# A change to a kernel

A Trainium2 kernel in Tile for eight cores. Each change is traced through the code before it is run; then its result is given, and at the end why.

## The inputs

From the reference program:

~~~python
D_MODEL = 2048
BATCH = 1
SEQ = 256
DEPTH = 2
N_MIXERS = 2
N_HGRN_LAYERS = (DEPTH + N_MIXERS - 1) // N_MIXERS
N_NSA_LAYERS = DEPTH // N_MIXERS
RMS_EPS = 1e-6
HGRN_HEAD_DIM = 128
HGRN_HEADS = D_MODEL // HGRN_HEAD_DIM
HGRN_WIDTH = HGRN_HEADS * HGRN_HEAD_DIM
HGRN_CHUNK = 64
NSA_HEAD_DIM = 128
NSA_HEADS = D_MODEL // NSA_HEAD_DIM
NSA_KV_GROUPS = 4
NSA_HPG = NSA_HEADS // NSA_KV_GROUPS
NSA_WIDTH = NSA_HEADS * NSA_HEAD_DIM
NSA_KV_WIDTH = NSA_KV_GROUPS * NSA_HEAD_DIM
N_BRANCH = 3
CMP_BLOCK = 32
CMP_STRIDE = 16
SEL_BLOCK = 64
N_SELECT = 16
WINDOW = 512
PHI_HIDDEN = 128
Q_BLOCK = 32
NSA_PROJ_SIZES = (NSA_WIDTH,) + (NSA_KV_WIDTH,) * 6 + (NSA_HEADS * N_BRANCH, NSA_WIDTH)
NSA_PROJ = sum(NSA_PROJ_SIZES)
NUM_BUCKETS = 32
MAX_DISTANCE = 128
NEG_INF = -1e30
FORCE_SCORE = 1e9
kernel_name = "hybrid_hgrn2_nsa_interleaved"
_first_inputs = setup_float32
_narrow_inputs = setup_float32
~~~

The reference program's inputs, by name, type and shape, before any split over the cores:

~~~text
x: bfloat16 [1, 256, 2048]
norm_gains: bfloat16 [2, 2048]
final_gain: bfloat16 [2048]
rel_bias: bfloat16 [32, 16]
hgrn_lb: bfloat16 [3, 2048]
hgrn_w_in: bfloat16 [1, 2048, 8192]
hgrn_head_gain: bfloat16 [1, 128]
hgrn_w_out: bfloat16 [1, 2048, 2048]
nsa_w_in: bfloat16 [1, 2048, 7216]
nsa_pe_k: bfloat16 [1, 32, 128]
nsa_pe_v: bfloat16 [1, 32, 128]
nsa_phi_k_w1: bfloat16 [1, 4096, 128]
nsa_phi_k_b1: bfloat16 [1, 128]
nsa_phi_k_w2: bfloat16 [1, 128, 128]
nsa_phi_v_w1: bfloat16 [1, 4096, 128]
nsa_phi_v_b1: bfloat16 [1, 128]
nsa_phi_v_w2: bfloat16 [1, 128, 128]
nsa_w_out: bfloat16 [1, 2048, 2048]
~~~

## The kernel

This version passes the check below.

~~~python
import math
from contextlib import ExitStack
import ml_dtypes
import numpy as np
import concourse.bass as bass
from concourse import mybir
BF = mybir.dt.bfloat16
F32 = mybir.dt.float32
I32 = mybir.dt.int32
ALU = mybir.AluOpType
ACTF = mybir.ActivationFunctionType
AX = mybir.AxisListType
ET = mybir.EngineType
GROUPS = [list(range(8))]
ALL = ("core_a", "core_b", "hbm")
NEG = -1e30
def input_shard_spec():
    return {
        "hgrn_w_out": (None, None, ALL),
        "nsa_w_out": (None, None, ALL),
    }
def _bucket(d):
    d = np.maximum(d, 0)
    f = np.maximum(d, 1).astype(np.float32) / np.float32(16)
    large = 16 + (np.log(f).astype(np.float32) / np.float32(math.log(8.0)) * np.float32(16)).astype(np.int32)
    large = np.minimum(large, 31)
    return np.where(d < 16, d, large)
def _onehot():
    oh = np.zeros((33, 512), dtype=np.float32)
    d = 255 - np.arange(512)
    b = _bucket(d)
    for w in range(512):
        oh[b[w] if d[w] >= 0 else 32, w] = 1.0
    return oh.astype(ml_dtypes.bfloat16)
def _consts():
    p = np.arange(128)[:, None]
    f = np.arange(128)[None, :]
    c = np.concatenate([p == f, p <= f, p + f == 127], axis=1).astype(np.float32)
    return c.astype(ml_dtypes.bfloat16)
def kernel(tc, ins, outs):
    nc = tc.nc
    out = outs[0]
    V, S, G, T, SY = nc.vector, nc.scalar, nc.gpsimd, nc.tensor, nc.sync
    x_d = ins["x"][0]
    wi1 = ins["hgrn_w_in"][0]
    wo1 = ins["hgrn_w_out"][0]
    wi2 = ins["nsa_w_in"][0]
    wo2 = ins["nsa_w_out"][0]
    ohd = nc.inline_tensor(_onehot(), name="konehot")
    kcd = nc.inline_tensor(_consts(), name="kconst")
    skew = nc.dram_tensor("skew", [2, 512], BF)
    def sync_dep(a, b, why):
        tc.add_manual_dep(
            a.ins, b.ins.name, mybir.DependencyInfo(mybir.DependencyClass.Sync, mybir.DependencyReason.DATA), reason=why
        )
    with ExitStack() as es:
        cp = es.enter_context(tc.tile_pool(name="consts", bufs=1))
        wk = es.enter_context(tc.tile_pool(name="work", bufs=1))
        ps = es.enter_context(tc.psum_pool(name="ps", bufs=8))
        es.enter_context(tc.manual_schedule(engines={ET.PE, ET.DVE, ET.Activation, ET.SP}))
        def pt(dtype=F32):
            return ps.tile([128, 512 if dtype == F32 else 1024], dtype, tag="b", name="pb")
        def wt(shape, dtype, name, tag=None, bufs=None):
            if tag is None:
                return wk.tile(shape, dtype, name=name)
            return wk.tile(shape, dtype, tag=tag, bufs=bufs, name=name)
        def w8(name):
            return wt([128, 16, 256], BF, name, "w8", 7)
        kc = cp.tile([128, 384], BF, name="kc")
        ident = kc[:, 0:128]
        tri = kc[:, 128:256]
        flip = kc[:, 256:384]
        xr = wt([128, 2, 2048], BF, "xr", "xx", 2)
        rowsA = cp.tile([16, 128], BF, name="rowsA")
        rowsL = cp.tile([32, 128], BF, name="rowsL")
        V.memset(rowsL[:], 0.0)
        x3 = x_d.rearrange("(i p) c -> p i c", p=128)
        SY.dma_start(out=kc[:, 0:128], in_=kcd[:, 0:128])
        for c in range(4):
            S.dma_start(out=xr[:, :, c * 512 : (c + 1) * 512], in_=x3[:, :, c * 512 : (c + 1) * 512])
        S.preload_act_table_set("natural_log_exp_and_others")
        SY.dma_start(out=rowsA[:], in_=ins["norm_gains"][0, :].rearrange("(a b) -> a b", b=128))
        pid = SY.partition_id()
        SY.dma_start(
            out=rowsL[0:6, :], in_=ins["hgrn_lb"][:, bass.ds(pid * 256, 256)].rearrange("j (a b) -> j a b", b=128)
        )
        def kp(ap):
            return ap.rearrange("(k p) c -> p k c", p=128)
        def load_rows(t, src, c0, n, a, b):
            return SY.dma_start(out=t[:, a:b, :], in_=kp(src[a * 128 : b * 128, bass.ds(c0, n)]))
        def load_cols(t, src, c0, n, chunks):
            step = 16 // chunks
            res = []
            for kk in range(0, 16, step):
                res.append(
                    SY.dma_start(
                        out=t[:, kk : kk + step, :], in_=kp(src[kk * 128 : (kk + step) * 128, bass.ds(c0, n)])
                    )
                )
            return res
        w1 = {}
        for n, blk in (("f", 1), ("q", 0), ("v", 2), ("z", 3)):
            w1[n] = w8("w1" + n)
            if n == "f":
                load_cols(w1[n], wi1, pid * 256 + blk * 2048, 256, 4)
                SY.dma_start(out=kc[:, 128:384], in_=kcd[:, 128:384])
            else:
                load_cols(w1[n], wi1, pid * 256 + blk * 2048, 256, 4)
        wo1t = w8("wo1t")
        for kk in (0, 8):
            SY.dma_start(out=wo1t[:, kk : kk + 8, :], in_=kp(wo1[kk * 128 : (kk + 8) * 128, :]))
        wkv = w8("wkv")
        load_cols(wkv, wi2, pid * 256 + 3072, 256, 2)
        wq2 = w8("wq2")
        wc = wt([128, 16, 128], BF, "wc")
        load_rows(wc, wi2, pid * 128 + 2048, 128, 0, 8)
        ph2 = cp.tile([128, 2, 128], BF, name="ph2")
        SY.dma_start(out=ph2[:, 0, :], in_=ins["nsa_phi_k_w2"][0])
        SY.dma_start(out=ph2[:, 1, :], in_=ins["nsa_phi_v_w2"][0])
        zero = cp.tile([128, 512], BF, name="zero")
        V.memset(zero[:], 0.0)
        onesf = cp.tile([128, 128], F32, name="onesf")
        V.memset(onesf[:], 1.0)
        epst = cp.tile([128, 1], F32, name="epst")
        V.memset(epst[:], 1e-6)
        onesn = cp.tile([128, 128], BF, name="onesn")
        V.memset(onesn[:], 1.0 / 128.0)
        oneb = cp.tile([128, 1], BF, name="oneb")
        V.memset(oneb[:], 1.0)
        ones8 = cp.tile([8, 128], BF, name="ones8")
        V.memset(ones8[:], 1.0)
        vpid = V.partition_id()
        vpar = V.snap(vpid % 2)
        vq4 = V.snap(vpid // 4)
        vq2 = V.snap(vpid // 2)
        identf = cp.tile([128, 128], F32, name="identf")
        G.tensor_copy(identf[:], ident)
        mask_i = cp.tile([128, 384], I32, name="mask_i")
        G.memset(mask_i[:, 128:256], 1)
        for o in (0, 256):
            G.tensor_copy(mask_i[:, o : o + 128], tri)
        kk_t = cp.tile([128, 4, 640], BF, name="kkt")
        G.memset(kk_t[:], 0.0)
        sct = cp.tile([128, 2, 384], BF, name="sct")
        G.memset(sct[:], 0.0)
        def warm(n):
            pw = pt()
            for _ in range(n):
                T.matmul(pw[:], zero[:, 0:128], zero[:], start=True, stop=True)
        warm(5)
        chp = pt(BF)
        T.transpose(chp[:, 0:16], rowsA[:], ident[0:16, 0:16])
        g0 = cp.tile([128, 16], F32, name="g0")
        V.tensor_copy(g0[:], chp[:, 0:16])
        ssq8 = cp.tile([128, 2, 4], F32, name="ssq8")
        junk = wt([128, 512], BF, "junk")
        def squares(cs):
            for c in cs:
                for i in range(2):
                    S.activation(
                        junk[:], xr[:, i, c * 512 : (c + 1) * 512], ACTF.Square, accum_out=ssq8[:, i, c : c + 1]
                    )
        squares(range(4))
        xT = wt([128, 16, 256], BF, "xT", "xx", 2)
        def xsrc(k):
            return xT[:, k, :]
        def mmT(p, w, c0, src, ks, first, last):
            for k in ks:
                T.matmul(p[:, 0:256], w[:, k, c0 : c0 + 128], src(k), start=(k == first), stop=(k == last))
        def xtrans(kk):
            p = pt(BF)
            pv = p[:].rearrange("p (k t) -> p k t", k=4)
            for k in range(4):
                for i in range(2):
                    T.transpose(
                        pv[:, k, i * 128 : (i + 1) * 128], xr[:, i, (kk + k) * 128 : (kk + k + 1) * 128], ident
                    )
            return pv
        def xevac(kk, pv, between=(None,) * 4):
            for k in range(4):
                V.tensor_scalar(xT[:, kk + k, :], pv[:, k, :], g0[:, kk + k : kk + k + 1], None, ALU.mult)
                if between[k] is not None:
                    between[k]()
        def rstd_from(ss, n, name):
            r = cp.tile([128, n], F32, name="rstd" + name)
            S.activation(r[:], ss, ACTF.Ln, scale=1.0 / 2048.0, bias=epst[:])
            S.activation(r[:], r[:], ACTF.Exp, scale=-0.5)
            return r
        pf = [pt(), pt()]
        def fproj(kk, js=(0, 1)):
            for j in js:
                mmT(pf[j], w1["f"], j * 128, xsrc, range(kk, kk + 4), 0, 15)
        tv = [xtrans(kk) for kk in (0, 4, 8, 12)]
        chp2 = pt(BF)
        T.transpose(chp2[:, 0:32], rowsL[:], ident[0:32, 0:32])
        lraw = cp.tile([128, 3, 2], F32, name="lraw")
        lbm = cp.tile([128, 2], F32, name="lbm")
        lbe = cp.tile([128, 3, 2], F32, name="lbe")
        lbs = cp.tile([128, 2], F32, name="lbs")
        lb = cp.tile([128, 2], F32, name="lb")
        oml = cp.tile([128, 2], F32, name="oml")
        noml = cp.tile([128, 2], F32, name="noml")
        def lb_sub():
            V.tensor_tensor(lbe[:], lraw[:], lbm[:].unsqueeze(1).to_broadcast([128, 3, 2]), ALU.subtract)
            S.activation(lbe[:], lbe[:], ACTF.Exp)
        xevac(0, tv[0])
        xevac(4, tv[1], (None, None, None, lambda: V.tensor_copy(lraw[:], chp2[:, 0:6].rearrange("p (j h) -> p j h", j=3))))
        xevac(8, tv[2], (
            lambda: V.tensor_tensor(lbm[:], lraw[:, 0, :], lraw[:, 1, :], ALU.max),
            lambda: V.tensor_tensor(lbm[:], lbm[:], lraw[:, 2, :], ALU.max),
            lb_sub, None,
        ))
        xevac(12, tv[3])
        for kk in (0, 4, 8, 12):
            fproj(kk)
        ssq = cp.tile([128, 2], F32, name="ssq")
        V.tensor_reduce(ssq[:], ssq8[:], AX.X, ALU.add)
        rstd1 = rstd_from(ssq[:], 2, "1")
        V.tensor_tensor(lbs[:], lbe[:, 0, :], lbe[:, 1, :], ALU.add)
        V.tensor_tensor(lbs[:], lbs[:], lbe[:, 2, :], ALU.add)
        V.reciprocal(lbs[:], lbs[:])
        dg = wt([128, 2, 128], F32, "dg")
        for i in range(2):
            V.tensor_scalar(dg[:, i, :], identf[:], rstd1[:, i : i + 1], None, ALU.mult)
        prb = pt()
        T.matmul(prb[:, 0:256], onesf[:], dg[:].rearrange("p i t -> p (i t)"), start=True, stop=True)
        rb1 = cp.tile([128, 256], F32, name="rb1")
        fp = wt([128, 2, 256], F32, "fp")
        fa = wt([128, 2, 256], F32, "fa")
        fb = wt([128, 2, 256], F32, "fb")
        for h in range(2):
            S.activation(fp[:, h, :], pf[h][:, 0:256], ACTF.Copy)
        for h in range(2):
            V.tensor_tensor(fp[:, h, :], fp[:, h, :], prb[:, 0:256], ALU.mult)
            V.tensor_scalar(fp[:, h, :], fp[:, h, :], -40.0, None, ALU.max)
            if h == 0:
                V.tensor_tensor(lb[:], lbe[:, 0, :], lbs[:], ALU.mult)
                V.tensor_scalar(oml[:], lb[:], -1.0, 1.0, ALU.mult, ALU.add)
                V.tensor_scalar(noml[:], lb[:], -1.0, None, ALU.add)
            S.activation(fp[:, h, :], fp[:, h, :], ACTF.Exp, scale=-1.0)
            S.activation(fb[:, h, :], fp[:, h, :], ACTF.Ln, bias=1.0)
            S.activation(fa[:, h, :], fp[:, h, :], ACTF.Ln, scale=lb[:, h : h + 1], bias=1.0)
        S.activation(rb1[:], prb[:, 0:256], ACTF.Copy)
        gpid = G.partition_id()
        rowsB = cp.tile([128, 128], BF, name="rowsB")
        G.memset(rowsB[:], 0.0)
        tab = cp.tile([64, 2], BF, name="tab")
        G.memset(tab[:], NEG)
        G.dma_start(out=rowsB[0:1, :], in_=ins["hgrn_head_gain"][0:1, :])
        G.dma_start(
            out=rowsB[1:3, :], in_=ins["norm_gains"][1, bass.ds(gpid * 256, 256)].rearrange("(a b) -> a b", b=128)
        )
        G.dma_start(out=tab[0:32, :], in_=ins["rel_bias"][:, bass.ds(gpid * 2, 2)])
        onehot = cp.tile([33, 512], BF, name="onehot")
        G.dma_start(out=onehot[:], in_=ohd[:, :])
        G.dma_start(out=rowsB[3:4, :], in_=ins["nsa_phi_k_b1"][0:1, :])
        G.dma_start(out=rowsB[4:5, :], in_=ins["nsa_phi_v_b1"][0:1, :])
        G.dma_start(out=rowsB[32:64, :], in_=ins["nsa_pe_k"][0])
        G.dma_start(out=rowsB[64:96, :], in_=ins["nsa_pe_v"][0])
        xs = cp.tile([128, 2, 256], BF, name="xs")
        G.tensor_copy(xs[:], xr[:, :, bass.ds(G.snap(gpid * 256), 256)])
        perm = cp.tile([128, 2, 2, 128], BF, name="perm")
        G.memset(perm[:], 0.0)
        for e in range(2):
            for hh in range(2):
                G.tensor_copy(perm[:, e, hh, 64 * hh : 64 * hh + 64], ident[:, e:128:2])
        kT = wt([128, 2, 256], BF, "kT")
        bb = wt([128, 2, 256], F32, "bb")
        b6 = bb[:].rearrange("p h (u i c) -> p h u i c", c=32, i=4)
        d1 = wt([128, 2, 256], F32, "d1")
        ee = cp.tile([128, 2, 48], F32, name="ee")
        eb = cp.tile([128, 2, 48], BF, name="eb")
        xk = wt([128, 2, 256], BF, "xk")
        xq = wt([128, 2, 256], F32, "xq")
        xqs = wt([128, 2, 256], F32, "xqs")
        qd = wt([128, 2, 256], BF, "qd")
        qr = wt([128, 2, 128], BF, "qr")
        G.memset(ee[:], 0.0)
        def gate_a(h):
            V.tensor_tensor_scan(bb[:, h, :], fa[:, h, :], fb[:, h, :], 0.0, ALU.add, ALU.subtract)
            V.tensor_tensor(
                d1[:, h, :].rearrange("p (n c) -> p n c", c=32), bb[:, h, :].rearrange("p (n c) -> p n c", c=32),
                bb[:, h, 15:256:32].unsqueeze(2).to_broadcast([128, 8, 32]), ALU.subtract,
            )
            V.tensor_scalar(d1[:, h, :], d1[:, h, :], -80.0, 80.0, ALU.max, ALU.min)
            e4 = ee[:, h, 0:40].rearrange("p (u i j) -> p u i j", u=2, i=5)
            mids = b6[:, h, :, :, 15]
            for i in range(1, 4):
                G.tensor_tensor(
                    e4[:, :, i, 0:i], mids[:, :, i : i + 1].to_broadcast([128, 2, i]), mids[:, :, 0:i], ALU.subtract
                )
            G.tensor_tensor(
                e4[:, 0, 4, :], bb[:, h, 127:128].to_broadcast([128, 4]), mids[:, 0, :], ALU.subtract
            )
            G.tensor_tensor(
                ee[:, h, 40:44], mids[:, 1, :], bb[:, h, 127:128].to_broadcast([128, 4]), ALU.subtract
            )
        def gate_b(h):
            S.activation(fb[:, h, :], fb[:, h, :], ACTF.Exp, scale=-1.0)
            S.activation(xk[:, h, :], d1[:, h, :], ACTF.Exp, scale=-1.0)
            S.activation(eb[:, h, :], ee[:, h, :], ACTF.Exp)
            S.activation(xq[:, h, :], d1[:, h, :], ACTF.Exp)
            (V if h == 0 else G).tensor_scalar(kT[:, h, :], fb[:, h, :], noml[:, h : h + 1], oml[:, h : h + 1], ALU.mult, ALU.add)
            G.tensor_tensor(xqs[:, h, :], xq[:, h, :], rb1[:], ALU.mult)
        def gate_c(h):
            kv_ = kk_t[:, 2 * h : 2 * h + 2, :]
            diag = kv_.rearrange("p a (i c) -> p a i c", c=160)[:, :, :, 0:32]
            V.tensor_tensor(
                diag, kT[:, h, :].rearrange("p (u i c) -> p u i c", i=4, c=32),
                xk[:, h, :].rearrange("p (u i c) -> p u i c", i=4, c=32), ALU.mult,
            )
            e4 = eb[:, h, 0:40].rearrange("p (u i j) -> p u i j", u=2, i=5)
            for i in range(1, 4):
                V.tensor_tensor(
                    kv_[:, :, i * 128 : i * 128 + 32 * i].rearrange("p a (j c) -> p a j c", c=32),
                    diag[:, :, 0:i, :], e4[:, :, i, 0:i].unsqueeze(3).to_broadcast([128, 2, i, 32]), ALU.mult,
                )
            V.tensor_tensor(
                kv_[:, 0, 512:640].rearrange("p (j c) -> p j c", c=32), diag[:, 0],
                e4[:, 0, 4, :].unsqueeze(2).to_broadcast([128, 4, 32]), ALU.mult,
            )
        pq = [pt(), pt()]
        for kk in range(0, 16, 4):
            for j in range(2):
                mmT(pq[j], w1["q"], j * 128, xsrc, range(kk, kk + 4), 0, 15)
        gate_a(0)
        gate_a(1)
        gate_b(0)
        gate_b(1)
        def gate_d(h):
            V.scalar_tensor_tensor(qd[:, h, :], pq[h][:, 0:256], 128.0 ** -0.5, xqs[:, h, :], ALU.mult, ALU.mult)
            V.tensor_tensor(
                qr[:, h, :].rearrange("p (i c) -> p i c", c=32), qd[:, h, 128:256].rearrange("p (i c) -> p i c", c=32),
                eb[:, h, 40:44].unsqueeze(2).to_broadcast([128, 4, 32]), ALU.mult,
            )
        vv = wt([128, 2, 256], BF, "vv")
        pvv = [pt(), pt()]
        def vproj(kk):
            for i in range(2):
                for k in range(kk, kk + 4):
                    T.matmul(
                        pvv[i][:, 0:256], xT[:, k, i * 128 : (i + 1) * 128], w1["v"][:, k, :],
                        start=(k == 0), stop=(k == 15),
                    )
        gate_c(0)
        gate_d(0)
        on = wt([128, 2, 256], F32, "on")
        og = [wt([128, 256], BF, f"og{h}") for h in range(2)]
        def scores(h):
            p = pt()
            for u in range(2):
                for i in range(4):
                    c0 = u * 256 + i * 32
                    T.matmul(
                        p[:, c0 : c0 + 32], kk_t[:, 2 * h + u, i * 128 : (i + 1) * 128],
                        qd[:, h, u * 128 + i * 32 : u * 128 + (i + 1) * 32], start=True, stop=True,
                    )
            T.matmul(p[:, 128:256], kk_t[:, 2 * h, 512:640], qr[:, h, :], start=True, stop=True)
            V.copy_predicated(sct[:, h, :], mask_i[:], p[:, 0:384])
        def values(h):
            po = pt()
            T.matmul(po[:, 0:256], vv[:, 0, h * 128 : (h + 1) * 128], sct[:, h, 0:256], start=True, stop=False)
            T.matmul(po[:, 128:256], vv[:, 1, h * 128 : (h + 1) * 128], sct[:, h, 256:384], start=False, stop=True)
            osq = wt([128, 256], BF, "osq", "osq", 2)
            S.activation(osq[:], po[:, 0:256], ACTF.Square)
            return po, osq
        rn = [wt([128, 256], F32, f"rn{h}") for h in range(2)]
        def hnorm_a(h, osq):
            pm = pt()
            T.matmul(pm[:, 0:256], onesn[:], osq[:], start=True, stop=True)
            return pm
        def rn_ln(h, pm):
            S.activation(rn[h][:], pm[:, 0:256], ACTF.Ln, bias=epst[:])
        def rn_exp(h):
            S.activation(rn[h][:], rn[h][:], ACTF.Exp, scale=-0.5)
        def hnorm_b(h, po):
            V.scalar_tensor_tensor(on[:, h, :], po[:, 0:256], chv[:, 0:1], rn[h][:], ALU.mult, ALU.mult)
        def silu_a(p, rb, name):
            z = wt([128, 256], F32, "zz" + name, "zz", 2)
            V.tensor_tensor(z[:], p[:, 0:256], rb[:], ALU.mult)
            e = wt([128, 256], F32, "ze" + name, "ze", 2)
            V.tensor_scalar(e[:], z[:], -40.0, None, ALU.max)
            return z, e
        def silu_b(e):
            S.activation(e[:], e[:], ACTF.Exp, scale=-1.0)
            S.activation(e[:], e[:], ACTF.Ln, bias=1.0)
            S.activation(e[:], e[:], ACTF.Exp, scale=-1.0)
        vproj(0)
        vproj(4)
        chb = pt(BF)
        T.transpose(chb[:, 0:128], rowsB[:], ident)
        chv = cp.tile([128, 5], F32, name="chv")
        V.tensor_copy(chv[:], chb[:, 0:5])
        peb = cp.tile([128, 2, 32], BF, name="peb")
        V.tensor_copy(peb[:], chb[:, 32:96].rearrange("p (a l) -> p a l", a=2))
        pes = cp.tile([128, 32], BF, name="pes")
        V.tensor_copy(pes[:], peb[:, bass.ds(vq4, 1), :].squeeze(1))
        vproj(8)
        scores(0)
        vproj(12)
        for i in range(2):
            S.activation(vv[:, i, :], pvv[i][:, 0:256], ACTF.Copy, scale=rstd1[:, i : i + 1])
        gate_c(1)
        gate_d(1)
        g1 = chv[:, 1:3]
        pz = [pt(), None]
        pz1 = [pt(), pt()]
        def zproj(j, kk):
            mmT(pz[j], w1["z"], j * 128, xsrc, range(kk, kk + 4), 0, 15)
        HALF = [slice(0, 128), slice(128, 256)]
        def zhalf(n, ks):
            for k in ks:
                T.matmul(pz1[n][:, 0:128], w1["z"][:, k, 128:256], xT[:, k, HALF[n]], start=(k == 0), stop=(k == 15))
        zproj(0, 0)
        po0, osq0 = values(0)
        zproj(0, 4)
        pm0 = hnorm_a(0, osq0)
        scores(1)
        rn_ln(0, pm0)
        rn_exp(0)
        zproj(0, 8)
        zproj(0, 12)
        po1, osq1 = values(1)
        hnorm_b(0, po0)
        z0, e0 = silu_a(pz[0], rb1, "0")
        V.tensor_tensor(z0[:], z0[:], on[:, 0, :], ALU.mult)
        S.activation(e0[:], e0[:], ACTF.Exp, scale=-1.0)
        zhalf(0, range(8))
        pm1 = hnorm_a(1, osq1)
        rn_ln(1, pm1)
        S.activation(e0[:], e0[:], ACTF.Ln, bias=1.0)
        S.activation(e0[:], e0[:], ACTF.Exp, scale=-1.0)
        rn_exp(1)
        zhalf(0, range(8, 16))
        zhalf(1, range(16))
        z1 = [wt([128, 128], F32, f"z1{n}") for n in range(2)]
        e1 = [wt([128, 128], F32, f"e1{n}") for n in range(2)]
        def zz1(n):
            V.tensor_tensor(z1[n][:], pz1[n][:, 0:128], rb1[:, HALF[n]], ALU.mult)
        def zc1(n):
            V.tensor_scalar(e1[n][:], z1[n][:], -40.0, None, ALU.max)
        zz1(0)
        zc1(0)
        first_og = V.tensor_tensor(og[0][:], z0[:], e0[:], ALU.mult)
        zz1(1)
        hnorm_b(1, po1)
        zc1(1)
        for n in range(2):
            V.tensor_tensor(z1[n][:], z1[n][:], on[:, 1, HALF[n]], ALU.mult)
        S.activation(e1[0][:], e1[0][:], ACTF.Exp, scale=-1.0)
        S.activation(e1[0][:], e1[0][:], ACTF.Ln, bias=1.0)
        S.activation(e1[0][:], e1[0][:], ACTF.Exp, scale=-1.0)
        S.activation(e1[1][:], e1[1][:], ACTF.Exp, scale=-1.0)
        S.activation(e1[1][:], e1[1][:], ACTF.Ln, bias=1.0)
        S.activation(e1[1][:], e1[1][:], ACTF.Exp, scale=-1.0)
        for n in range(2):
            last_og = V.tensor_tensor(og[1][:, HALF[n]], z1[n][:], e1[n][:], ALU.mult)
        pxs = pt(BF)
        for i in range(2):
            for j in range(2):
                T.transpose(
                    pxs[:, j * 256 + i * 128 : j * 256 + (i + 1) * 128], xs[:, i, j * 128 : (j + 1) * 128], ident
                )
        prr = pt()
        T.matmul(prr[0:2, :], tab[0:33, :], onehot[:], start=True, stop=True)
        ppe = pt()
        for e in range(2):
            for hh in range(2):
                T.matmul(
                    ppe[:, e * 16 : e * 16 + 16], perm[:, e, hh, :], pes[:, 16 * hh : 16 * hh + 16],
                    start=(hh == 0), stop=(hh == 1),
                )
        def ags(cc, moves):
            incs = [
                cc.remote_dma_broadcast_einops(d, c, remote_sem=cc.sems[n], repeat=pat)
                for n, (d, c, pat) in enumerate(moves)
            ]
            for n, (d, c, pat) in enumerate(moves):
                cc.wait_inc(cc.sems[n], incs[n], acquire=[d])
        GA = "R p f -> S p R f"
        oall = [wt([128, 8, 256], BF, f"oall{h}") for h in range(2)]
        with tc.collective(
            replica_groups=GROUPS, shared_outs=[oall[0][:], oall[1][:]], sems=2, stream="o"
        ) as cc:
            ags(cc, [(oall[h][:], og[h][:], GA) for h in range(2)])
        xsT = wt([128, 2, 256], F32, "xsT")
        V.tensor_copy(xsT[:], pxs[:, 0:512].rearrange("p (j t) -> p j t", j=2))
        xsg = wt([128, 2, 256], F32, "xsg")
        for j in range(2):
            V.tensor_scalar(xsg[:, j, :], xsT[:, j, :], g1[:, j : j + 1], None, ALU.mult)
        rr = cp.tile([2, 512], BF, name="rr")
        V.tensor_copy(rr[:], prr[0:2, :])
        kx = wt([128, 2, 256], BF, "kx")
        V.tensor_copy(kx[:, :, 240:256], ppe[:, 0:32].rearrange("p (e l) -> p e l", e=2))
        cb1 = cp.tile([128, 1], F32, name="cb1")
        V.tensor_copy(cb1[:], chv[:, 3:5][:, bass.ds(vq4, 1)])
        gm = cp.tile([128, 1], F32, name="gm")
        V.tensor_scalar(gm[:], tri[:, 30:31], -1.0, 1.0, ALU.mult, ALU.add)
        ld = load_rows(wq2, wi2, pid * 256, 256, 0, 2)
        sync_dep(ld, first_og, "loads behind the gather")
        ld = load_rows(wc, wi2, pid * 128 + 2048, 128, 8, 16)
        sync_dep(ld, last_og, "loads behind the gather")
        load_rows(wq2, wi2, pid * 256, 256, 2, 8)
        SY.dma_start(out=skew[:, :], in_=rr[:])
        warm(6)
        py = [pt(), pt()]
        for h in range(2):
            for j in range(2):
                for r in range(8):
                    T.matmul(
                        py[j][:, 0:256], wo1t[:, 2 * r + h, j * 128 : (j + 1) * 128], oall[h][:, r, :],
                        start=(h == 0 and r == 0), stop=(h == 1 and r == 7),
                    )
        x1T = wt([128, 2, 256], F32, "x1T")
        msg = [wt([128, 256], BF, f"msg{j}") for j in range(2)]
        sqx = wt([128, 2, 256], BF, "sqx")
        pst = pt()
        x1r = wt([128, 2, 256], F32, "x1r")
        pxr = pt()
        for j in range(2):
            V.scalar_tensor_tensor(msg[j][:], py[j][:, 0:256], g1[:, j : j + 1], xsg[:, j, :], ALU.mult, ALU.add)
            V.tensor_tensor(x1T[:, j, :], py[j][:, 0:256], xsT[:, j, :], ALU.add)
            S.activation(sqx[:, j, :], x1T[:, j, :], ACTF.Square)
            for i in range(2):
                T.transpose(
                    pxr[:, i * 256 + j * 128 : i * 256 + (j + 1) * 128], x1T[:, j, i * 128 : (i + 1) * 128], identf[:]
                )
        for j in range(2):
            T.matmul(pst[0:1, 0:256], oneb[:], sqx[:, j, :], start=(j == 0), stop=(j == 1))
        cS = cp.tile([1, 2, 256], BF, name="cS")
        V.tensor_copy(cS[:, 0, :], pst[0:1, 0:256])
        last_c = V.tensor_tensor(cS[:, 1, :], pst[0:1, 0:256], cS[:, 0, :], ALU.subtract)
        xall = [wt([128, 8, 256], BF, f"xall{j}") for j in range(2)]
        cR = cp.tile([8, 2, 256], BF, name="cR")
        with tc.collective(
            replica_groups=GROUPS, shared_outs=[xall[0][:], xall[1][:], cR[:]], sems=3, stream="x"
        ) as cc:
            ags(cc, [(xall[j][:], msg[j][:], GA) for j in range(2)]
                + [(cR[:].rearrange("p a f -> p (a f)"), cS[:].rearrange("p a f -> p (a f)"), "R p f -> S (R p) f")])
        phw = w8("phw")
        def load_phi(n, cond):
            src = ins[f"nsa_phi_{n}_w1"][0].rearrange("(lh ll dp e) h -> lh dp ll (e h)", lh=2, ll=16, e=2)
            for lh in range(2):
                SY.dma_start(out=phw[lh * 64 : (lh + 1) * 64, :, :], in_=src[lh], cond=cond)
        ld = load_rows(wq2, wi2, pid * 256, 256, 8, 16)
        sync_dep(ld, last_c, "loads behind the gather")
        load_phi("k", pid < 4)
        load_phi("v", pid >= 4)
        biasF = cp.tile([128, 2, 384], BF, name="biasF")
        V.tensor_copy(x1r[:], pxr[:].rearrange("p (i c) -> p i c", i=2))
        EV = range(0, 16, 2)
        OD = range(1, 16, 2)
        def hsrc(k):
            return xall[k % 2][:, k // 2, :]
        def mm2(p, w, c0, ks, first=0, last=15):
            mmT(p, w, c0, hsrc, ks, first, last)
        EVOD = list(EV) + list(OD)
        pkv = [pt(), pt()]
        for u in range(2):
            mm2(pkv[u], wkv, u * 128, EV)
        for u in range(2):
            mm2(pkv[u], wkv, u * 128, OD)
        stg = wt([128, 8, 256], BF, "stg")
        G.memset(stg[:], 0.0)
        rcv = wt([128, 8, 256], BF, "rcv")
        stg4 = stg[:].rearrange("p (a b) f -> p a b f", a=2)
        for u in range(2):
            last_stg = V.tensor_copy(
                stg4[:, bass.ds(vpar, 1), 2 * u : 2 * u + 2, :].squeeze(1),
                pkv[u][:, 0:256].unsqueeze(1).to_broadcast([128, 2, 256]),
            )
        with tc.collective(replica_groups=GROUPS, shared_outs=[rcv[:]], sems=1, stream="kv") as cc:
            inc = cc.remote_dma_broadcast_einops(
                rcv[:], stg[:], remote_sem=cc.sems[0], rearrange="R p S f -> S p R f"
            )
            cc.wait_inc(cc.sems[0], inc, acquire=[rcv[:]])
        for h in range(2):
            ld = SY.dma_start(out=biasF[:, h, :], in_=bass.AP(skew, h * 512, [[1, 128], [1, 384]]))
            if h == 0:
                sync_dep(ld, last_stg, "loads behind the exchange")
        wg = wt([128, 16, 6], BF, "wg")
        SY.dma_start(out=wg[:], in_=kp(wi2[:, bass.ds(pid * 6 + 5120, 6)]))
        wz2 = w8("wz2")
        load_cols(wz2, wi2, pid * 256 + 5168, 256, 2)
        wo2t = w8("wo2t")
        gfin = cp.tile([128, 256], BF, name="gfin")
        pr2 = pt()
        for a in range(2):
            T.matmul(pr2[:, 0:256], ones8[:], cR[:, a, :], start=(a == 0), stop=(a == 1))
        for i in range(2):
            for a in range(2):
                T.matmul(
                    pr2[:, 256 + i : 257 + i], cR[:, a, i * 128 : (i + 1) * 128], ones8[:, 0:1],
                    start=(a == 0), stop=(a == 1),
                )
        rb2x = cp.tile([128, 258], F32, name="rb2x")
        S.activation(rb2x[:], pr2[:, 0:258], ACTF.Ln, scale=1.0 / 2048.0, bias=epst[:])
        S.activation(rb2x[:], rb2x[:], ACTF.Exp, scale=-0.5)
        S.preload_act_table_set("exp_and_others")
        rb2 = rb2x[:, 0:256]
        hrs = cp.tile([128, 2], F32, name="hrs")
        V.tensor_scalar(hrs[:], rb2x[:, 256:258], 0.5, None, ALU.mult)
        pcu = pt()
        mm2(pcu, wc, 0, EVOD)
        cu = wt([128, 256], BF, "cu")
        V.tensor_tensor(cu[:], pcu[:, 0:256], rb2, ALU.mult)
        q2 = wt([128, 2, 256], BF, "q2")
        pq2 = [pt(), pt()]
        mm2(pq2[0], wq2, 0, range(8), 0, 15)
        ppm = pt()
        for e in range(2):
            for hh in range(2):
                T.matmul(
                    ppm[:, e * 240 : (e + 1) * 240], perm[:, e, hh, :], cu[:, 16 * hh : 16 * hh + 240],
                    start=(hh == 0), stop=(hh == 1),
                )
        S.activation(kx[:, :, 0:240], ppm[:, 0:480].rearrange("p (e t) -> p e t", e=2), ACTF.Copy)
        mm2(pq2[0], wq2, 0, range(8, 16), 0, 15)
        kvl = wt([128, 4, 256], BF, "kvl")
        rcv4 = rcv[:].rearrange("p (n b) f -> p n b f", b=2)
        rbb = rb2.unsqueeze(1).to_broadcast([128, 2, 256])
        gq4 = G.snap(gpid // 4)
        G.tensor_tensor(kvl[:, 1:4:2, :], rcv4[:, 1:4:2, bass.ds(gq4, 1), :].squeeze(2), rbb, ALU.mult)
        V.tensor_tensor(kvl[:, 0:4:2, :], rcv4[:, 0:4:2, bass.ds(vq4, 1), :].squeeze(2), rbb, ALU.mult)
        V.scalar_tensor_tensor(q2[:, 0, :], pq2[0][:, 0:256], 128.0 ** -0.5, rb2, ALU.mult, ALU.mult)
        pcm = pt()
        for ll in range(16):
            for e in range(2):
                T.matmul(
                    pcm[:, 0:16], phw[:, ll, e * 128 : (e + 1) * 128], kx[:, e, ll : ll + 241 : 16],
                    start=(ll == 0 and e == 0), stop=(ll == 15 and e == 1),
                )
        pa, pbk = [None, None], [None, None]
        nm = [cp.tile([128, 2, 2], F32, name=f"nm{h}") for h in range(2)]
        sm = [cp.tile([128, 2, 2], F32, name=f"sm{h}") for h in range(2)]
        cf = [cp.tile([128, 2, 2], F32, name=f"cf{h}") for h in range(2)]
        pr0 = [wt([128, 2, 128], BF, f"pra{h}") for h in range(2)]
        pr1 = [wt([128, 2, 256], BF, f"prb{h}") for h in range(2)]
        def logits(h):
            pa[h] = pt()
            pbk[h] = pt()
            for b in range(2):
                o = pbk[h][:, b * 128 : (b + 1) * 128]
                T.matmul(o, q2[:, h, 0:128], kvl[:, 2 * b, 0:128], start=True, stop=False)
                T.matmul(o, flip, biasF[:, h, 128:256], start=False, stop=True)
            for b in range(2):
                o = pa[h][:, b * 256 : (b + 1) * 256]
                T.matmul(o, q2[:, h, 128:256], kvl[:, 2 * b, :], start=True, stop=False)
                T.matmul(o, flip, biasF[:, h, 0:256], start=False, stop=True)
        def lsrc(h, i):
            return (pbk[h][:, 0:256] if i == 0 else pa[h][:]).rearrange("p (b s) -> p b s", b=2)
        def pdst(h, i):
            return pr0[h] if i == 0 else pr1[h]
        def smax(h, i):
            V.tensor_reduce(nm[h][:, i, :], lsrc(h, i), AX.X, ALU.max, negate=True)
            for b in range(2):
                S.activation(
                    pdst(h, i)[:, b, :], lsrc(h, i)[:, b, :], ACTF.Exp, bias=nm[h][:, i, b : b + 1],
                    accum_out=sm[h][:, i, b : b + 1],
                )
        def norm_a(h, i):
            V.reciprocal(sm[h][:, i, :], sm[h][:, i, :])
            V.tensor_tensor(cf[h][:, i, :], gt[:, i, 3 * h + 1 : 3 * h + 3], sm[h][:, i, :], ALU.mult)
        def norm_b(h, i):
            for b in range(2):
                (G if (h, i) == (0, 1) else V).tensor_scalar(
                    pdst(h, i)[:, b, :], pdst(h, i)[:, b, :], cf[h][:, i, b : b + 1], None, ALU.mult
                )
        prT0 = wt([128, 4, 128], BF, "prT0")
        prT1 = wt([128, 8, 128], BF, "prT1")
        ph2s = cp.tile([128, 128], BF, name="ph2s")
        V.tensor_scalar(ph2s[:], ph2[:, bass.ds(vq4, 1), :].squeeze(1), 0.5, None, ALU.mult)
        u = cp.tile([128, 15], F32, name="u")
        u2 = cp.tile([128, 15], F32, name="u2")
        V.tensor_tensor(cb1[:], cb1[:], pcm[:, 15:16], ALU.add)
        V.tensor_scalar(u[:], pcm[:, 0:15], cb1[:], None, ALU.add)
        S.activation(u2[:], pcm[:, 0:15], ACTF.Square, bias=cb1[:])
        V.scalar_tensor_tensor(u2[:], u2[:], 1.0 / 0.044715, u[:], ALU.add, ALU.mult)
        S.activation(u2[:], u2[:], ACTF.Tanh, scale=math.sqrt(2.0 / math.pi) * 0.044715)
        gu = cp.tile([128, 15], BF, name="gu")
        V.scalar_tensor_tensor(gu[:], u2[:], 1.0, u[:], ALU.add, ALU.mult)
        logits(0)
        gt = cp.tile([128, 2, 6], F32, name="gt")
        pg = pt()
        for i in range(2):
            for k in range(16):
                T.matmul(
                    pg[:, i * 8 : i * 8 + 6], hsrc(k)[:, i * 128 : (i + 1) * 128], wg[:, k, :], start=(k == 0), stop=(k == 15)
                )
        smax(0, 0)
        for i in range(2):
            S.activation(gt[:, i, :], pg[:, i * 8 : i * 8 + 6], ACTF.Tanh, scale=hrs[:, i : i + 1])
        smax(0, 1)
        pw2 = pt()
        mm2(pq2[1], wq2, 128, range(8), 0, 15)
        T.matmul(pw2[:, 0:15], ph2s[:], gu[:], start=True, stop=True)
        cms = cp.tile([128, 16], BF, name="cms")
        G.memset(cms[:], 0.0)
        last_cm = V.tensor_copy(cms[:, 0:15], pw2[:, 0:15])
        for kk in range(0, 16, 8):
            ld = SY.dma_start(out=wo2t[:, kk : kk + 8, :], in_=kp(wo2[kk * 128 : (kk + 8) * 128, :]))
            if kk == 0:
                sync_dep(ld, last_cm, "loads behind the exchange")
        SY.dma_start(
            out=gfin[:], in_=ins["final_gain"][bass.ds(pid * 256, 256)].unsqueeze(0).to_broadcast([128, 256])
        )
        cma = cp.tile([128, 8, 16], BF, name="cma")
        with tc.collective(replica_groups=GROUPS, shared_outs=[cma[:]], sems=1, stream="c") as cc:
            ags(cc, [(cma[:], cms[:], GA)])
        mm2(pq2[1], wq2, 128, range(8, 16), 0, 15)
        V.tensor_scalar(gt[:], gt[:], 0.5, 0.5, ALU.mult, ALU.add)
        gt4 = gt[:, 0, :].rearrange("p (h b) -> p h b", h=2)[:, :, 0]
        V.tensor_scalar(gt4, gt4, gm[:], None, ALU.mult)
        norm_a(0, 0)
        V.scalar_tensor_tensor(q2[:, 1, :], pq2[1][:, 0:256], 128.0 ** -0.5, rb2, ALU.mult, ALU.mult)
        norm_b(0, 0)
        pvt = pt(BF)
        for b in range(2):
            for i in range(2):
                T.transpose(
                    pvt[:, i * 256 + b * 128 : i * 256 + (b + 1) * 128], kvl[:, 2 * b + 1, i * 128 : (i + 1) * 128], ident
                )
        vsw = wt([128, 2, 256], BF, "vsw")
        S.activation(vsw[:], pvt[:, 0:512].rearrange("p (i c) -> p i c", i=2), ACTF.Copy)
        norm_a(0, 1)
        norm_b(0, 1)
        pz2 = [[pt()] * 2, [pt()] * 2]
        zg = [wt([128, 2, 128], F32, f"zg{i}") for i in range(2)]
        zt = [wt([128, 2, 128], F32, f"zt{i}") for i in range(2)]
        def zmm(i, h, ks):
            for k in ks:
                T.matmul(
                    pz2[i][h][:, h * 128 : (h + 1) * 128], wz2[:, k, h * 128 : (h + 1) * 128], hsrc(k)[:, HALF[i]],
                    start=(k == 0), stop=(k == 15),
                )
        def zgate(i, hs):
            n = hs.stop - hs.start
            V.tensor_tensor(
                zg[i][:, hs, :], pz2[i][hs.start][:, hs.start * 128 : hs.stop * 128].rearrange("p (h t) -> p h t", h=n),
                rb2x[:, HALF[i]].unsqueeze(1).to_broadcast([128, n, 128]), ALU.mult,
            )
        def zgate2(i, hs):
            S.activation(zt[i][:, hs, :], zg[i][:, hs, :], ACTF.Tanh, scale=0.5)
        def zgate3(i, hs):
            V.scalar_tensor_tensor(zg[i][:, hs, :], zt[i][:, hs, :], 1.0, zg[i][:, hs, :], ALU.add, ALU.mult)
        zmm(0, 0, range(8))
        logits(1)
        cma4 = cma[:].rearrange("p (n g) j -> p n g j", n=2)
        cmk = cp.tile([128, 16], BF, name="cmk")
        cmv = cp.tile([128, 4, 32], BF, name="cmv")
        G.memset(cmv[:], 0.0)
        vcm = cp.tile([128, 4, 128], BF, name="vcm")
        G.memset(vcm[:], 0.0)
        V.tensor_copy(cmk[:], cma4[:, 0, bass.ds(vq2, 1), :].squeeze(1))
        V.tensor_copy(cmv[:, :, 0:15], cma4[:, 1, bass.ds(vq2, 1), 0:15].to_broadcast([128, 4, 15]))
        pc = pt()
        for h in range(2):
            for i in range(2):
                o = pc[:, (2 * h + i) * 16 : (2 * h + i) * 16 + 15]
                u0 = 159 if i == 0 else 31
                T.matmul(o, q2[:, h, i * 128 : (i + 1) * 128], cmk[:, 0:15], start=True, stop=False)
                T.matmul(o, flip, biasF[:, h, u0 : u0 + 225 : 16], start=False, stop=True)
        pvc = pt(BF)
        T.transpose(pvc[:, 0:128], cmv[:].rearrange("p a j -> p (a j)"), ident)
        zmm(0, 0, range(8, 16))
        zmm(0, 1, range(16))
        pc4 = pc[:, 0:64].rearrange("p (a j) -> p a j", a=4)[:, :, 0:15]
        cmx = cp.tile([128, 4], F32, name="cmx")
        cl = cp.tile([128, 4, 15], F32, name="cl")
        csm = cp.tile([128, 2, 2], F32, name="csm")
        ccf = cp.tile([128, 2, 2], F32, name="ccf")
        pcr = cp.tile([128, 4, 32], BF, name="pcr")
        G.memset(pcr[:], 0.0)
        smax(1, 0)
        V.tensor_reduce(cmx[:], pc4, AX.X, ALU.max)
        V.tensor_tensor(cl[:], pc4, cmx[:].unsqueeze(2).to_broadcast([128, 4, 15]), ALU.subtract)
        S.activation(cl[:], cl[:], ACTF.Exp)
        smax(1, 1)
        norm_a(1, 0)
        V.tensor_reduce(csm[:].rearrange("p h i -> p (h i)"), cl[:], AX.X, ALU.add)
        norm_b(1, 0)
        V.reciprocal(csm[:], csm[:])
        V.tensor_tensor(ccf[:], gt[:, :, 0:6:3].rearrange("p i h -> p h i"), csm[:], ALU.mult)
        V.tensor_tensor(
            pcr[:, :, 0:15], cl[:], ccf[:].rearrange("p h i -> p (h i)").unsqueeze(2).to_broadcast([128, 4, 15]), ALU.mult
        )
        zgate(0, slice(0, 2))
        zgate2(0, slice(0, 2))
        pT0 = pt(BF)
        for h in range(2):
            for b in range(2):
                o = (2 * h + b) * 128
                T.transpose(pT0[:, o : o + 128], pr0[h][:, b, :], ident)
        S.activation(prT0[:], pT0[:, 0:512].rearrange("p (a t) -> p a t", a=4), ACTF.Copy)
        for q in range(4):
            r = slice(32 * q, 32 * q + 32)
            S.activation(vcm[r, q, :], pvc[r, 0:128], ACTF.Copy)
        pTc = pt(BF)
        pcT = cp.tile([128, 128], BF, name="pcT")
        zmm(1, 0, range(8))
        T.transpose(pTc[:, 0:128], pcr[:].rearrange("p a j -> p (a j)"), ident)
        norm_a(1, 1)
        V.tensor_copy(pcT[:], pTc[:, 0:128])
        zgate3(0, slice(0, 2))
        norm_b(1, 1)
        po = [[pt()] * 2, [pt(), pt()]]
        at = [wt([128, 256], BF, f"at{i}") for i in range(2)]
        def pv(i, hs):
            for h in hs:
                o = po[i][h][:, h * 128 : (h + 1) * 128]
                for b in range(2):
                    vb = slice(b * 128, (b + 1) * 128)
                    if i == 0:
                        T.matmul(o, vsw[:, 0, vb], prT0[:, 2 * h + b, :], start=(b == 0), stop=False)
                    else:
                        for sh in range(2):
                            T.matmul(
                                o, vsw[:, sh, vb], prT1[:, (2 * h + b) * 2 + sh, :], start=(b == 0 and sh == 0), stop=False
                            )
                T.matmul(o, vcm[:, 2 * h + i, :], pcT[:], start=False, stop=True)
        def att(i, hs):
            V.scalar_tensor_tensor(
                at[i][:, hs.start * 128 : hs.stop * 128], po[i][hs.start][:, hs.start * 128 : hs.stop * 128], 0.5,
                zg[i][:, hs, :].rearrange("p h t -> p (h t)"), ALU.mult, ALU.mult,
            )
        pv(0, range(2))
        att(0, slice(0, 2))
        zmm(1, 0, range(8, 16))
        for h in range(2):
            pT1 = pt(BF)
            for b in range(2):
                for sh in range(2):
                    o = (2 * b + sh) * 128
                    T.transpose(pT1[:, o : o + 128], pr1[h][:, b, sh * 128 : (sh + 1) * 128], ident)
            src = pT1[:, 0:512].rearrange("p (a t) -> p a t", a=4)
            if h == 0:
                S.activation(prT1[:, 0:4, :], src, ACTF.Copy)
            else:
                V.tensor_copy(prT1[:, 4:8, :], src)
            if h == 0:
                zmm(1, 1, range(16))
        zgate(1, slice(0, 2))
        zgate2(1, slice(0, 2))
        zgate3(1, slice(0, 2))
        for h in range(2):
            pv(1, [h])
            att(1, slice(h, h + 1))
        S.preload_act_table_set("natural_log_exp_and_others")
        aall = [wt([128, 8, 256], BF, "aall0"), wt([128, 8, 128], BF, "aall1"), wt([128, 8, 128], BF, "aall2")]
        with tc.collective(
            replica_groups=GROUPS, shared_outs=[a[:] for a in aall], sems=3, stream="a"
        ) as cc:
            ags(cc, [(aall[0][:], at[0][:], GA)] + [(aall[1 + h][:], at[1][:, HALF[h]], GA) for h in range(2)])
        PIECES = [(i, c) for i in range(2) for c in range(2)]
        py3 = [pt() for _ in PIECES]
        def proj2(n, h, lhs):
            c = PIECES[n][1]
            for r in range(8):
                T.matmul(
                    py3[n][:, 0:128], lhs(r), wo2t[:, 2 * r + h, HALF[c]],
                    start=(r == 0 and h == 0), stop=(r == 7 and h == 1),
                )
        for n in range(2):
            for h in range(2):
                proj2(n, h, lambda r: aall[0][:, r, HALF[h]])
        for h in range(2):
            for n in range(2, 4):
                proj2(n, h, lambda r: aall[1 + h][:, r, :])
        x2 = [wt([128, 128], F32, f"x2{n}") for n in range(4)]
        msgf = [wt([128, 65], F32, f"msgf{n}") for n in range(4)]
        def message(n):
            i, c = PIECES[n]
            V.tensor_tensor(x2[n][:], py3[n][:, 0:128], x1r[:, i, HALF[c]], ALU.add)
            S.activation(junk[:, 0:128], x2[n][:], ACTF.Square, accum_out=msgf[n][:, 64:65])
            V.tensor_tensor(msgf[n][:].bitcast(BF)[:, 0:128], x2[n][:], gfin[:, HALF[c]], ALU.mult)
        for n in range(4):
            message(n)
        fall = [wt([128, 2, 8, 65], F32, f"fall{i}") for i in range(2)]
        falls = [fall[i][:, c] for i, c in PIECES]
        with tc.collective(replica_groups=GROUPS, shared_outs=falls, sems=4, stream="f") as cc:
            ags(cc, [(falls[n], msgf[n][:], GA) for n in range(4)])
        fin = wt([128, 2, 8, 256], BF, "fin", "xx", 2)
        ss3 = cp.tile([128, 2], F32, name="ss3")
        def store(i, r, n):
            SY.dma_start(
                out=out[0, i * 128 : (i + 1) * 128, r * 256 : (r + n) * 256],
                in_=fin[:, i, r : r + n].rearrange("p r c -> p (r c)"),
            )
        for i in range(2):
            V.tensor_reduce(ss3[:, i : i + 1], fall[i][:, :, :, 64], AX.XY, ALU.add)
            r3 = rstd_from(ss3[:, i : i + 1], 1, f"f{i}")
            fb1 = fall[i][:].rearrange("p a r f -> p (a r) f").bitcast(BF)
            for r, n in ((0, 4), (4, 4)) if i == 0 else ((0, 3), (3, 5)):
                for a in range(2):
                    V.tensor_scalar(
                        fin[:, i, r : r + n, HALF[a]], fb1[:, a * 8 + r : a * 8 + r + n, 0:128], r3[:], None, ALU.mult
                    )
                store(i, r, n)
~~~

## The check

Each version is built for the chip and then run in the instruction-level simulator with its race detector on. The run must end, and the outputs must be finite and agree with the reference within bounds. A version can fail by a data race, a semaphore race, a deadlock, NaN or inf, wrong values, a read of memory that it has not written, or a refusal by the build. The simulator fills memory that was never written with NaN and refuses most reads of bytes that still belong to an earlier tile. Tile gives a tile its slot at its first write; tiles of one tag take their slots in the order in which the code first writes them, while other ready work may be reordered; a deadlock over slots is found when the kernel is built.

## Change 1, to the kernel above

~~~diff
--- before.py
+++ after.py
@@ -724,7 +724,7 @@
         S.activation(vsw[:], pvt[:, 0:512].rearrange("p (i c) -> p i c", i=2), ACTF.Copy)
         norm_a(0, 1)
         norm_b(0, 1)
-        pz2 = [[pt()] * 2, [pt()] * 2]
+        pz2 = [[pt()] * 2, [pt(), pt()]]
         zg = [wt([128, 2, 128], F32, f"zg{i}") for i in range(2)]
         zt = [wt([128, 2, 128], F32, f"zt{i}") for i in range(2)]
         def zmm(i, h, ks):
@@ -749,8 +749,7 @@
         cmk = cp.tile([128, 16], BF, name="cmk")
         cmv = cp.tile([128, 4, 32], BF, name="cmv")
         G.memset(cmv[:], 0.0)
-        vcm = cp.tile([128, 4, 128], BF, name="vcm")
-        G.memset(vcm[:], 0.0)
+        vcm = cp.tile([128, 128], BF, name="vcm")
         V.tensor_copy(cmk[:], cma4[:, 0, bass.ds(vq2, 1), :].squeeze(1))
         V.tensor_copy(cmv[:, :, 0:15], cma4[:, 1, bass.ds(vq2, 1), 0:15].to_broadcast([128, 4, 15]))
         pc = pt()
@@ -775,26 +774,24 @@
         V.tensor_reduce(cmx[:], pc4, AX.X, ALU.max)
         V.tensor_tensor(cl[:], pc4, cmx[:].unsqueeze(2).to_broadcast([128, 4, 15]), ALU.subtract)
         S.activation(cl[:], cl[:], ACTF.Exp)
+        S.activation(vcm[:], pvc[:, 0:128], ACTF.Copy)
         smax(1, 1)
         norm_a(1, 0)
         V.tensor_reduce(csm[:].rearrange("p h i -> p (h i)"), cl[:], AX.X, ALU.add)
         norm_b(1, 0)
         V.reciprocal(csm[:], csm[:])
+        zgate(0, slice(0, 2))
         V.tensor_tensor(ccf[:], gt[:, :, 0:6:3].rearrange("p i h -> p h i"), csm[:], ALU.mult)
         V.tensor_tensor(
             pcr[:, :, 0:15], cl[:], ccf[:].rearrange("p h i -> p (h i)").unsqueeze(2).to_broadcast([128, 4, 15]), ALU.mult
         )
-        zgate(0, slice(0, 2))
-        zgate2(0, slice(0, 2))
         pT0 = pt(BF)
         for h in range(2):
             for b in range(2):
                 o = (2 * h + b) * 128
                 T.transpose(pT0[:, o : o + 128], pr0[h][:, b, :], ident)
         S.activation(prT0[:], pT0[:, 0:512].rearrange("p (a t) -> p a t", a=4), ACTF.Copy)
-        for q in range(4):
-            r = slice(32 * q, 32 * q + 32)
-            S.activation(vcm[r, q, :], pvc[r, 0:128], ACTF.Copy)
+        zgate2(0, slice(0, 2))
         pTc = pt(BF)
         pcT = cp.tile([128, 128], BF, name="pcT")
         zmm(1, 0, range(8))
@@ -817,7 +814,8 @@
                             T.matmul(
                                 o, vsw[:, sh, vb], prT1[:, (2 * h + b) * 2 + sh, :], start=(b == 0 and sh == 0), stop=False
                             )
-                T.matmul(o, vcm[:, 2 * h + i, :], pcT[:], start=False, stop=True)
+                r = slice(32 * (2 * h + i), 32 * (2 * h + i) + 32)
+                T.matmul(o, vcm[r, :], pcT[r, :], start=False, stop=True)
         def att(i, hs):
             V.scalar_tensor_tensor(
                 at[i][:, hs.start * 128 : hs.stop * 128], po[i][hs.start][:, hs.start * 128 : hs.stop * 128], 0.5,
@@ -835,13 +833,15 @@
             src = pT1[:, 0:512].rearrange("p (a t) -> p a t", a=4)
             if h == 0:
                 S.activation(prT1[:, 0:4, :], src, ACTF.Copy)
+                zgate(1, slice(0, 1))
+                zgate2(1, slice(0, 1))
             else:
                 V.tensor_copy(prT1[:, 4:8, :], src)
-            if h == 0:
-                zmm(1, 1, range(16))
-        zgate(1, slice(0, 2))
-        zgate2(1, slice(0, 2))
-        zgate3(1, slice(0, 2))
+        zgate3(1, slice(0, 1))
+        zmm(1, 1, range(16))
+        zgate(1, slice(1, 2))
+        zgate2(1, slice(1, 2))
+        zgate3(1, slice(1, 2))
         for h in range(2):
             pv(1, [h])
             att(1, slice(h, h + 1))
~~~

### Trace

1. The diff, hunk by hunk.
   - `pz2`: row 1 becomes two tiles of PSUM tag "b" (8 bufs) instead of one shared tile.
   - `vcm`: from [128, 4, 128] with a GpSimd memset to [128, 128] without one.
   - ACT gains `S.activation(vcm[:], pvc[:, 0:128], ACTF.Copy)` before `smax(1, 1)`. `zgate(0, ...)` moves ahead of `ccf`, and `zgate2(0, ...)` moves behind the `prT0` copy. The four per-quadrant `vcm` copies go.
   - `pv`: the last matmul takes `vcm[r, :]` and `pcT[r, :]`, with r = 32 partitions from 32*(2h+i).
   - Tail: the gate for i=1 is split by h, and `zmm(1, 1, ...)` moves behind both `pT1` rounds.

2. Who writes `vcm` now? `cmv` [128, 4, 32] is zeroed by GpSimd, and columns 0:15 of all four groups then get the same values by broadcast. Its transpose puts row 32a+j of `pvc` at value j of copy a, with rows 32a+15 to 32a+31 zero. One activation copies all 128 rows and 128 columns as bf16 in SBUF. Every byte later read through `vcm[r, :]` is written by it, so the lost memset leaves no hole.

3. Is the product the same? Formerly slot 2h+i of `vcm` held `pvc` rows only in quadrant q=2h+i and zeros elsewhere, so a K=128 product kept only that quadrant. `pcr` has axis a = 2h+i from `p h i -> p (h i)`, so `pcT` row 32a+j is the probability of (h, i). For (h,i) = (0,0), (0,1), (1,0), (1,1) the slices start at 0, 64·0+32 = 32, 64 and 96. The K=32 product over those rows is the same sum. Rows 15 to 31 of each slice are zero in `pcT`, because `pcr` is memset and only 0:15 is written. The values agree.

4. Is a 32-row matmul at partitions 32, 64 and 96 legal? The Trainium skill's page on TensorE allows row tiles at 0/32/64/96, provided the position matches where `lhsT` and `rhs` start. Both operands are sliced by the same r, K is 32 and M is 128, and the output begins at partition 0. No line passes a position, so it has to come from the operands' starts; how the builder derives it is not visible. By the hardware rule it is allowed.

5. Can row tiles collide in one PSUM bank? The Trainium skill's page on PSUM warns that two TensorE writes from different row tiles of one tiling mode into the same bank and quadrant raise a collision, or give wrong sums. Tile keeps only queue order there.
   - `pv(0, range(2))` uses one bank, `po[0]`, for both heads. The order is: two K=128 matmuls to columns 0:128, the K=32 matmul at rows 0:32, two K=128 matmuls to columns 128:256, and the K=32 matmul at rows 64:96.
   - Each neighbouring pair shares row groups, because the K=128 matmul occupies all four. The 0:32 and 64:96 matmuls are never adjacent, so a full-array matmul stands between them.
   - For i=1, `po[1]` has two separate tiles. Each receives four K=128 matmuls and one K=32 matmul, at rows 32:64 or 96:128. The last matmul for h=0 and the full ones for h=1 go to different banks.
   
   The skill also has MATMULs starting and completing in program order. The collision needs overlap between disjoint row groups, and the intervening full-array matmuls keep the two row tiles apart. A detector that compares row tiles without regard to what lies between could still object; that risk stays.

6. Accumulation: the first matmul of each column range has `start=True`, and the last has `start=False, stop=True`. In `po[0]` the second head's start clears the bank's bits after the first head's group is finished, so nothing of head 0 is still to be added.

7. `zgate(0, slice(0, 2))` moved earlier. `pz2[0]` is still one tile for both h. `zmm(0, 0, ...)` and `zmm(0, 1, range(16))` are issued on PE before `pT0`, and DVE waits for them. None of those matmuls needs `ccf` or `pcr`, so no cycle is made. `zgate2(0)` follows on ACT after the `prT0` copy, and `zgate3(0)` comes later on DVE. `zg[0]` is written before `zt[0]` is read.

8. The split gate for i=1. `zmm(1, 0, ...)` covers k=0:8 and 8:16 into `pz2[1][0]` columns 0:128, both issued before the loop. `zgate(1, slice(0, 1))` has n=1 and reads `pz2[1][0][:, 0:128]`; `rb2x` broadcasts to [128, 1, 128]. `zgate(1, slice(1, 2))` reads `pz2[1][1][:, 128:256]`, just what `zmm(1, 1, range(16))` writes. Both halves of `zg[1]` exist before `att(1, slice(h, h + 1))`.

9. Would the extra PSUM tile exhaust the eight slots? First writes in order: `pz2[0]`, `pbk[1]`, `pa[1]`, `pc`, `pvc`, `pT0`, `pz2[1][0]`, `pTc`, `po[0]`, two `pT1`, `pz2[1][1]`, two `po[1]`, four `py3`.
   - At `pvc`, at most five of these are live, with `pa[0]` and `pbk[0]` already read by `smax(0, ...)`.
   - At `pT0`, the readers of `pbk[1]`, `pa[1]`, `pc`, `pvc` and `pz2[0]` are all earlier in text; the `pvc` copy now comes earlier than before.
   - At `pz2[1][1]`, `pz2[1][0]` and both `pT1` have had their last readers.
   
   Each release lies earlier in program order on in-order engines, so a waiting PE write never blocks its own release. SBUF use falls.

10. ACT's new `vcm` copy waits for the `pvc` transpose, which PE issues right after `pc`, and `S.activation(cl[:], ...)` ahead of it already needs `pc`. No later ACT result feeds that transpose. No deadlock follows.

11. Weighing: values, writes, slots and order all close. The riskiest new access is `T.matmul(o, vcm[r, :], pcT[r, :], ...)`, with rows 0:32 and 64:96 into the one bank of `po[0]`. It is closed by the K=128 matmuls on `vsw[:, 0, vb]` between them. The forecast is a pass; the remaining doubt is a bank conflict across row tiles, or a refusal of the start at 96.

Verdict before the run: it passes the check (chance of passing: 69 in 100).

### Result

The version failed with a data race.

~~~text
concourse.bass_interp.WorkerRaceCondition: Worker process crashed during simulation: 2 (exit code 1), 3 (exit code 1), 4 (exit code 1), 5 (exit code 1), 6 (exit code 1), 7 (exit code 1), 8 (exit code 1)
Worker 2 raised bass_rust.PsumBankConflict: PSUM bank conflict (core 1): PE WRITE(pb_1117) and the earlier PE WRITE(pb_1117) both use PSUM bank 2, partitions 0-31, and nothing orders them: the earlier instruction is PE instruction #983 and engine PE is only synchronized with PE instructions through #977. PSUM collision: two Tensor Engine matmuls from different row tiles (stationary operands at SBUF partitions 0 and 64, tiling mode 32x128) write the same PSUM bank quadrant (partitions 0-127 and 0-127) without ordering. The PE array runs different row tiles of one tiling mode concurrently; on tr [cut]
Prior Instruction I-1124 :  PE Matmult wait:S[DVE_88]>=136 out=[dt.float32@pb_1117_set:[[512, 128], [1, 128]]] in=[dt.bfloat16@pcT_1101_set:[[128, 32], [1, 128]], dt.bfloat16@vcm_1030_set:[[128, 32], [1, 128]]] start_tensor_calc=False stop_tensor_calc=True tile_size=(32, 128) tile_position=(0, 0) ldweights=False  layer=timed_kernel
Current Instruction I-1127 :  PE Matmult out=[dt.float32@pb_1117_set+128:[[512, 128], [1, 128]]] in=[dt.bfloat16@pcT_1101_set+8192:[[128, 32], [1, 128]], dt.bfloat16@vcm_1030_set+8192:[[128, 32], [1, 128]]] start_tensor_calc=False stop_tensor_calc=True tile_size=(32, 128) tile_position=(64, 0) ldweights=False  update:S[PE_88]+=6 layer=timed_kernel
Prior Instruction Traceback:
File "kernel.py", line 824, in kernel
pv(0, range(2))
File "kernel.py", line 818, in pv
T.matmul(o, vcm[r, :], pcT[r, :], start=False, stop=True)
~~~

## Trying a fix

The message names two TensorE writes to `pb_1117`, which is `po[0]`, bank 2. The prior I-1124 (PE instruction #983) is head 0's `T.matmul(o, vcm[r, :], pcT[r, :], ...)` at partition 0. The current I-1127 is head 1's at partition 64, output +128, both in mode 32x128. PE is synchronized with itself only through #977. The change's row slice `r` made two row tiles, while `po = [[pt()] * 2, ...]` keeps both heads in one bank. The two K=128 matmuls between them give queue order, not the completion order that step 5 took from them. The message is cut after "on tr". A repair can supply separate banks or a wait. One tile per head needs no wait; `att(0, ...)` must then read each tile. `po[1]` already has two.

~~~diff
--- before.py
+++ after.py
@@ -801,5 +801,5 @@
         zgate3(0, slice(0, 2))
         norm_b(1, 1)
-        po = [[pt()] * 2, [pt(), pt()]]
+        po = [[pt(), pt()], [pt(), pt()]]
         at = [wt([128, 256], BF, f"at{i}") for i in range(2)]
         def pv(i, hs):
@@ -823,5 +823,6 @@
             )
         pv(0, range(2))
-        att(0, slice(0, 2))
+        for h in range(2):
+            att(0, slice(h, h + 1))
         zmm(1, 0, range(8, 16))
         for h in range(2):
~~~

Each of the four 32-row matmuls now writes its own tile, and a reused bank waits for its DVE reader, which waited for PE. The new risk is one more PSUM tile. The tiles eight first writes back from `po[0][1]`, `pz2[1][1]` and `po[1][1]` are `pbk[1]`, `pvc` and `pz2[1][0]`, all with earlier readers. No deadlock is expected. A second hidden fault is the main doubt, and a pass is forecast. Chance of passing: 91 in 100.

The patched version passed the check.

The run confirms that separate tiles in row 0 of `po` close the conflict and that the tags still fit; the patched version was not run on a chip. The patch cures the fault and adds no wait between heads. It gives up the shared tile and the single `att(0, ...)` call. The words "not the completion order" above are false: the Trainium skill's TensorE page has MATMULs completing in program order. That page also has matmuls of different row tiles overlapping while they complete in order, so this order alone does not separate them.

## Why change 1 failed

The deciding rule is in the message and in the Trainium skill's PSUM page: different row tiles of one tiling mode must not write one bank quadrant unordered, and software has to order them. Tile adds nothing beyond queue order, which the detector does not accept here. Before the change `vcm[:, 2 * h + i, :]` and `pcT[:]` spanned 128 partitions, so there was one row position and a shared bank was safe.

The skill measures such overlapping writes as error 1004 or silently wrong sums. Whether the full-array matmuls between would keep these two apart on a chip is not settled; not run.

The trace in hindsight. Step 5 went wrong. It found the very pair and then closed it with "the intervening full-array matmuls keep the two row tiles apart". The program order of MATMULs that it cites is on the skill's TensorE page, but the PSUM page leaves synchronization between row tiles to software, and step 5 itself had noted that Tile keeps only queue order. `po = [[pt()] * 2, ...]` beside the new `vcm[r, :]` showed the breach; row 1, with `[pt(), pt()]`, already met the rule.

Step 11 repeated that closure, though it named the right access and kept the bank conflict as a doubt. Step 4 left open how the position is derived: the message shows `tile_position=(0, 0)` and `(64, 0)`, which match the operands' starts. Step 11's doubt about a refusal of the start at 96 is answered by the patched version, which keeps that slice in `pv(1, [h])` and passed.

To carry over. When a matmul is narrowed to a partition slice whose start differs between calls, check that calls at different row starts of one tiling mode write different PSUM tiles or different partition quadrants of a bank, or have a wait or an explicit drain between them; PE queue order, even with full-array matmuls between, does not satisfy the check.
